# A change to a kernel

A Trainium2 kernel in raw Bass. Each change is traced through the code before it is run; then its result is given, and at the end why.

## The inputs

From the reference program:

~~~python
D_MODEL = 1024
BATCH = 1
SEQ = 256
DEPTH = 2
DEC_BATCH = 1
DEC_SEQ = 64
PAST_LEN = 256
CHUNK = 64
D_PLE = 256
N_ATT = (DEPTH + 1) // 2
N_REC = DEPTH // 2
HEAD_DIM = 64
FOX_HEADS = 8
Q_BLOCK = 128
SWA_HEADS = 8
SWA_KV_HEADS = 2
SWA_GROUP = SWA_HEADS // SWA_KV_HEADS
WINDOW = 128
WINDOW_CHUNKS = WINDOW // CHUNK
ML_HEADS = 4
ML_QK = 128
ML_V = 256
D_FF = 4096
CONV_W = 3
EPS = 1e-6
NEG = -1e30
ATT_SIZES = (FOX_HEADS * HEAD_DIM, FOX_HEADS * HEAD_DIM, FOX_HEADS * HEAD_DIM, FOX_HEADS, SWA_HEADS * HEAD_DIM, SWA_KV_HEADS * HEAD_DIM, SWA_KV_HEADS * HEAD_DIM)
REC_SIZES = (ML_HEADS * ML_QK, ML_HEADS * ML_QK, ML_HEADS * ML_V, ML_HEADS, ML_HEADS, ML_HEADS * ML_V)
ATT_IN = 3 * FOX_HEADS * HEAD_DIM + FOX_HEADS + SWA_HEADS * HEAD_DIM + 2 * SWA_KV_HEADS * HEAD_DIM
REC_IN = 2 * ML_HEADS * ML_QK + 2 * ML_HEADS * ML_V + 2 * ML_HEADS
ATT_OUT = (FOX_HEADS + SWA_HEADS) * HEAD_DIM
REC_OUT = ML_HEADS * ML_V
~~~

The reference program's inputs, by name, type and shape:

~~~text
x_prompt: float32 [1, 256, 1024]
x_sample: float32 [1, 64, 1024]
p_prompt: float32 [2, 1, 256, 256]
p_sample: float32 [2, 1, 64, 256]
cache_fox_k: float32 [1, 1, 256, 8, 64]
cache_fox_v: float32 [1, 1, 256, 8, 64]
cache_fox_logf: float32 [1, 1, 256, 8]
cache_swa_k: float32 [1, 1, 128, 2, 64]
cache_swa_v: float32 [1, 1, 128, 2, 64]
state_mlstm_c: float32 [1, 1, 4, 128, 256]
state_mlstm_n: float32 [1, 1, 4, 128]
state_mlstm_m: float32 [1, 1, 4]
state_ffn_conv: float32 [2, 1, 2, 4096]
ln_mix_pre: float32 [2, 1024]
ln_mix_post: float32 [2, 1024]
ln_ffn_pre: float32 [2, 1024]
ln_ffn_post: float32 [2, 1024]
w_att_in: float32 [1, 1024, 2312]
fox_fb: float32 [1, 8]
swa_sink: float32 [1, 8]
w_att_out: float32 [1, 1024, 1024]
w_rec_in: float32 [1, 1024, 3080]
rec_ig_b: float32 [1, 4]
rec_fg_b: float32 [1, 4]
rec_norm: float32 [1, 1024]
w_rec_out: float32 [1, 1024, 1024]
w_ffn_up: float32 [2, 1024, 8192]
ffn_conv_w: float32 [2, 3, 4096]
ffn_conv_b: float32 [2, 4096]
w_ffn_down: float32 [2, 4096, 1024]
w_ple: float32 [2, 256, 1024]
w_ple_gate: float32 [2, 1024, 1024]
~~~

## The kernel

This version passes the check below. Parts that the changes do not touch are left out, as marked.

~~~python
from contextlib import ExitStack
import concourse.bass as bass
from concourse import mybir
ACT = mybir.ActivationFunctionType
ALU = mybir.AluOpType
F32 = mybir.dt.float32
F32R = mybir.dt.float32r
X = mybir.AxisListType.X
P = 128
D = 1024
KT = D // P
TP, TS = 256, 64
T = TP + TS
# ... lines 14 to 16 left out
PAST = 256
HD = 64
NH = 8
MH, DK, DV = 4, 128, 256
EPS = 1e-6
NEG = -1e30
R = 4
TOK = [(0, 128), (128, 128), (256, 64)]
ATT_COLS = [P * j for j in range(12)] + [1544 + P * j for j in range(6)]
REC_COLS = [P * j for j in range(8)] + [2056 + P * j for j in range(8)] + [1024 + P * j for j in range(8)]
UNITS, at = {}, 0
for l, n_in in ((0, len(ATT_COLS)), (1, len(REC_COLS))):
    for name, n in ((f"in{l}", n_in), (f"out{l}", 8), (f"up{l}", 2 * FT), (f"down{l}", FT), (f"ple{l}", 2), (f"gate{l}", 8)):
        UNITS[name] = at
        at += n
N_UNITS = at
AHEAD = 3
# ... lines 34 to 55 left out
def recurrent_events():
# ... lines 57 to 61 left out
    for h in range(MH):
        halves = [("half", 18 + 2 * h + n // 2, n % 2) for n in range(4)] if h < MH - 1 else []
        out += [("vtok", h, t) for t in range(3)]
        for piece in (("chunk", h, 0), ("half",), ("chunk", h, 1), ("intra", h, 0), ("chunk", h, 2), ("half",), ("chunk", h, 3),
                      ("intra", h, 1), ("chunk", h, 4), ("intra", h, 2), ("half",), ("half",), ("heads", h)):
            if piece == ("half",):
                out += [halves.pop(0)] if halves else []
# ... lines 69 to 78 stand in the diff
        elif e[0] == "values" and e[1] % 6 == 0:
# ... lines 80 to 101 left out
NORMS = {f"{stage}{l}": 4 * l + i for l in range(2) for i, stage in enumerate(("mixpre", "mixpost", "ffnpre", "ffnpost"))}
def eights(stage, j):
    return 8 * (NORMS[stage] // 2) + j + 1
def encoder_step(nc, I, O):
    ctx = ExitStack()
    with ctx:
# ... lines 108 to 110 left out
        def sem(name):
            if name not in made:
                made[name] = ctx.enter_context(nc.semaphore(name))
            return made[name]
# ... lines 115 to 120 left out
        scr0 = base + 8 * T * 4
        scr1 = base + FT * T * 4 + 24 * T * 4
        OH, OL = FH[:, 0:8, :], FL[:, 24:32, :]
        cursor = [scr0]
        def scratch(name, shape, dt=F32):
            n = 4
            for s in shape[1:]:
                n *= s
            a = cursor[0]
            cursor[0] += (n + 31) // 32 * 32
            assert cursor[0] <= scr1, (name, cursor[0] - scr1)
            return nc_at(name, shape, dt, offset=a)
        xtok = scratch("xtok", [P, 3, D])
        petok = scratch("petok", [P, 2, 3, 256])
        prow = scratch("prow", [P, 2, P])
        nrow = scratch("nrow", [P, 2, P])
        pef = scratch("pef", [P, 4, T])
        wnr = scratch("wnr", [P, 2, KT, 8])
# ... lines 139 to 151 stand in the diff
        kdup = scratch("kdup", [P, 2, T])
# ... lines 153 to 156 left out
        kcs = scratch("kcs", [P, P])
# ... lines 158 to 160 left out
        FrowR = scratch("FrowR", [104, TP + PAST + TS], F32R)
# ... lines 162 to 168 left out
        cursor[0] = scr0
# ... lines 170 to 191 left out
        mix = sb("mix", [P, KT, T])
        sqb = sb("sqb", [P, KT, T])
# ... lines 194 to 201 left out
        diag = cv[:].rearrange("p s t -> p (s t)")[:, 0:3 * P].rearrange("p (t c) -> p t c", t=3)
        rstd = sb("rstd", [P, T])
        rstd2 = sb("rstd2", [P, T])
        PC = sb("PC", [P, 2, P])
        NC = sb("NC", [P, 2, P])
        cs = sb("cs", [P, 4, FT])
        csT = sb("csT", [P, P])
        peH = sb("peH", [P, 4, T], F32R)
        peL = sb("peL", [P, 4, T], F32R)
        wnH = sb("wnH", [P, 2, KT, 8], F32R)
        wnL = sb("wnL", [P, 2, KT, 8], F32R)
        ident = sb("ident", [P, P])
        ones = sb("ones", [P, P])
# ... lines 215 to 220 left out
        rcol = sb("rcol", [P, 3])
        bcol = sb("bcol", [8, 4])
        sgb = us
        bank = [ctx.enter_context(nc.psum_tensor(f"bank{i}", [P, 512], F32)) for i in range(8)]
        raw_landed = [sem(f"raw_landed{i}") for i in range(R)]
        hi_ready, lo_ready, unit_used = sem("hi_ready"), sem("lo_ready"), sem("unit_used")
        bank_done = [sem(f"bank_done{i}") for i in range(4)]
        def gid(name, i=0):
            return GROUPS[name, i]
        def gbank(g):
            return bank[g % 4]
        READ = {}
# ... lines 233 to 239 stand in the diff
            read_by(name, signal, n)
        for i in range(6):
            READ[gid("y", i)] = ("ytok", i + 1)
# ... lines 243 to 250 stand in the diff
        for l in range(2):
# ... lines 252 to 263 left out
        for gi in range(len(GROUPS)):
# ... lines 265 to 267 left out
        def bank_free(eng, g):
            if g >= 4:
                name, value = READ[g - 4]
                eng.wait_ge(sem(name), value)
        def bank_full(eng, g, it=0):
            signal, value = FULL[g]
            eng.wait_ge(signal, value + it)
# ... lines 275 to 288 left out
                eng.wait_ge(sem("sq"), 8 * NORMS[stage] + j + 1)
# ... lines 290 to 348 left out
        def _(pool):
# ... lines 350 to 363 left out
            par, ld_pe, ld_cache = sem("ld_par1"), sem("ld_pe"), sem("ld_cache")
# ... lines 365 to 367 left out
            for i, nm in enumerate(("ln_mix_pre", "ln_mix_post", "ln_ffn_pre", "ln_ffn_post")):
                pool.dma_start(nrow[64 + 8 * i:72 + 8 * i, 1, :], I[nm][1].rearrange("(j c) -> j c", c=P)).then_inc(par, 16)
            pool.dma_start(nrow[96:104, 1, :], I["rec_norm"][0].rearrange("(j c) -> j c", c=P)).then_inc(par, 16)
# ... lines 371 to 385 stand in the diff
            link(g.memset(Ub[0:64, 64:128], 0.0))
# ... lines 387 to 397 left out
            st = sem("stored")
            n_st = [0]
# ... lines 400 to 402 left out
            def inverse_rms(stage):
                pool.wait_ge(sem("ms"), NORMS[stage] + 1)
# ... lines 405 to 411 stand in the diff
                    pool.wait_ge(sem("post_odd"), k)
                    g.tensor_tensor(xT[:, j, :], xT[:, j, :], mix[:, j, :], ALU.add).then_inc(sem("x_odd"), 1)
# ... lines 414 to 420 stand in the diff
                    store(O["p_fox_logf"][0, 0].rearrange("(t p) h -> p t h", p=P), lftok[:, 0:2, :])
                    store(O["s_fox_logf"][0, 0], lftok[0:TS, 2, :])
# ... lines 423 to 433 left out
                else:
# ... lines 435 to 449 left out
                    store(O["p_ml_m"][0], mprev[0:1, 5, :])
# ... lines 451 to 460 stand in the diff
                        pool.wait_ge(sem(f"us{l}"), it * 2 + (s + 1))
                        g.tensor_tensor(fb[:, s, 0:TP], cv[:, s, 0:TP], us[:, s, 0:TP], ALU.mult)
                        g.tensor_tensor(fb[:, s, TP:T], cv[:, s, TP + 2:T + 2], us[:, s, TP:T], ALU.mult)
                        tail = gp[:, s, 192:324].rearrange("p (b r) -> p b r", b=2)[:, :, 64:66]
                        dst = cs[:, :, bass.ds(it * 2 + s, 1)].rearrange("p (b r) j -> p b (r j)", b=2)
# ... lines 466 to 473 left out
        def _(pe):
# ... lines 475 to 498 left out
            def stats(stage):
                for j in (0, KT - 1):
                    if j:
                        pe.wait_ge(sem("sq"), 8 * NORMS[stage] + KT)
                    else:
                        pe.wait_ge(sem("sq_added"), (KT - 2) * (NORMS[stage] + 1))
                    for t, c in enumerate((0, P, T - P)):
                        m = mmul(bank[4][:, t:t + 1], sqb[:, j, c:c + P], ones[:, 0:1], start=j == 0 and t == 0, stop=j > 0,
# ... lines 507 to 516 stand in the diff
                for t, (t0, n) in enumerate(TOK):
                    m = trans(gbank(gi)[:, t0:t0 + n], src(t, n)[:, col * P:(col + 1) * P], ident[0:n, 0:n])
# ... lines 519 to 536 stand in the diff
                pe.wait_ge(sem("narrow_split"), 1)
                out = gbank(gi)[0:8, 0:T]
                for k in range(KT):
                    mmul(out, wnH[:, l, k, :], hH[:, k, :], start=k == 0, stop=False)
                    mmul(out, wnH[:, l, k, :], hL[:, k, :], start=False, stop=False)
                    m = mmul(out, wnL[:, l, k, :], hH[:, k, :], start=False, stop=k == KT - 1)
                m.then_inc(bank_done[gi % 4], 1)
# ... lines 544 to 548 left out
            def input_attention():
                ahead([UNITS["in0"] + i for i in range(AHEAD)], [gid("in0", i) for i in range(AHEAD)], hH, hL,
# ... lines 551 to 577 stand in the diff
                for e in attention_events():
# ... lines 579 to 588 left out
            def turn_forget():
                pe.wait_ge(sem("lf_ready"), 1)
                for t, (t0, n) in enumerate(TOK):
                    m = trans(bank[5][0:n, t * 8:t * 8 + 8], lfz[:, 0, t0:t0 + n], ident[0:8, 0:8])
                m.then_inc(sem("lf_tr"), 1)
            def sum_forget():
                pe.wait_ge(sem("const2"), 1)
                pe.wait_ge(sem("lf_tok"), 1)
                L = [lftok[:, 0, :], lftok[:, 1, :], lftok[0:64, 2, :]]
                Cc = [clf[:, 0, :], clf[:, 1, :]]
                U, N1 = Ut[:], ones[:]
                def run_sum(out, terms):
                    for i, (a, b) in enumerate(terms):
                        m = mmul(out, a, b, start=i == 0, stop=i == len(terms) - 1)
                    return m
                run_sum(bank[6][:, 0:8], [(U, L[0])])
                run_sum(bank[6][:, 8:16], [(N1, L[0]), (U, L[1])])
                run_sum(bank[6][0:64, 16:24], [(N1[:, 0:64], Cc[0]), (N1[:, 0:64], Cc[1]), (Ut[0:64, 0:64], L[2])])
                run_sum(bank[7][0:8, 0:128], [(L[0], U)])
                run_sum(bank[7][0:8, 128:256], [(L[0], N1), (L[1], U)])
                run_sum(bank[5][0:8, 0:128], [(Cc[0], U)])
                run_sum(bank[5][0:8, 128:256], [(Cc[0], N1), (Cc[1], U)])
                run_sum(bank[5][0:8, 256:320], [(Cc[0], N1[:, 0:64]), (Cc[1], N1[:, 0:64]), (L[2], Ut[0:64, 0:64])]).then_inc(sem("F_sums"), 1)
# ... lines 612 to 616 left out
                pe.wait_ge(sem("in_read0"), 12 if kind < 2 else 18)
# ... lines 618 to 626 left out
                    pe.wait_ge(sem("in_read0"), 18)
# ... lines 628 to 777 left out
            for l in range(2):
# ... lines 779 to 782 left out
                for i in range(8):
                    gi = gid(f"out{l}", i)
                    bank_free(pe, gi)
                    unit(UNITS[f"out{l}"] + i, gbank(gi)[:, 0:T], OH, OL,
                         hook=(lambda k: pe.wait_ge(sem(f"o_lo{l}"), k + 1)) if i == 0 else None)
                stats(f"mixpost{l}")
                spread_rms(f"mixpost{l}")
                u0, g0 = UNITS[f"up{l}"], gid(f"up{l}", 0)
                ahead(range(u0, u0 + AHEAD), range(g0, g0 + AHEAD), hH, hL,
                      lambda k: pe.wait_ge(sem("h_lo"), eights(f"ffnpre{l}", k)))
                stats(f"ffnpre{l}")
                bank_free(pe, g0 + 3)
# ... lines 795 to 801 left out
                for i in range(8):
# ... lines 803 to 807 left out
                    if i == 0:
                        gi = gid(f"cs{l}", 0)
                        bank_free(pe, gi)
                        trans(gbank(gi)[:, 0:P], cs[:].rearrange("p a j -> p (a j)"), ident[:]).then_inc(bank_done[gi % 4], 1)
                stats(f"ffnpost{l}")
                for i in range(8):
                    if i == 3:
                        spread_rms(f"ffnpost{l}")
                    gi = gid(f"ple{l}", i)
                    bank_free(pe, gi)
                    u = UNITS[f"ple{l}"] + i // 4
# ... lines 819 to 847 left out
        def _(act):
# ... lines 849 to 856 stand in the diff
            act.dma_start(wnr[:, 1], I["w_rec_in"][0][:, 2048:2056].rearrange("(k p) c -> p k c", p=P)).then_inc(sem("ld_narrow"), 16)
            def hi(u, it=None):
                if it is None:
                    if u >= N_UNITS:
                        return
                    act.wait_ge(raw_landed[u % R], 16 * (u // R + 1))
                    if u >= R:
                        act.wait_ge(unit_used, u - R + 1)
                else:
                    act.wait_ge(raw_landed[u % R], it * 16 + 16 * (u // R + 1))
                    act.wait_ge(unit_used, it * 4 + (u - R + 1))
                A(wh[:, u % R, :], raw[:, u % R, :], ACT.Copy).then_inc(hi_ready, 1)
# ... lines 869 to 874 stand in the diff
                n = TOK[t][1]
                bank_full(act, gi)
                dst = (Vtok, Ktok, Stok)[kind]
# ... lines 878 to 898 left out
            def o_hi(j):
                gi = gid("o", j)
                bank_full(act, gi)
                A(OH[:, j, :], gbank(gi)[:, 0:T], ACT.Copy).then_inc(sem("o_hi0"), 1)
            def input_attention():
# ... lines 904 to 931 stand in the diff
# ... lines 932 to 943 left out
            def input_recurrent():
# ... lines 945 to 948 left out
                for e in recurrent_events():
# ... lines 950 to 1009 left out
                    elif name == "heads":
                        for v in range(2):
# ... lines 1012 to 1018 stand in the diff
# ... lines 1019 to 1021 left out
# ... lines 1022 to 1030 stand in the diff
                act.wait_ge(sem(f"scratch_out{l}"), 1)
                u0 = UNITS[f"up{l}"]
# ... lines 1033 to 1045 left out
                u0 = UNITS[f"down{l}"]
                for i in range(8):
                    for q in range(4):
# ... lines 1049 to 1056 stand in the diff
                    bank_full(act, gi)
                    A(sqb[:, i, :], gbank(gi)[:, 0:T], ACT.Copy).then_inc(sem(f"ple_sb{l}"), 1)
# ... lines 1059 to 1066 stand in the diff
                x_hi(0)
                ple_copy(6)
# ... lines 1069 to 1091 left out
        def _(dve):
            V = nc.vector
            def lo(u, it=None):
                if it is None:
                    if u >= N_UNITS:
                        return
                    dve.wait_ge(hi_ready, u + 1)
                else:
                    dve.wait_ge(hi_ready, it * 4 + (u + 1))
                V.tensor_tensor(wl[:, u % R, :], raw[:, u % R, :], wh[:, u % R, :].bitcast(F32), ALU.subtract).then_inc(lo_ready, 1)
            def prenorm_lo(stage, l, j, col):
                dve.wait_ge(sem("h_hi"), eights(stage, j))
                V.scalar_tensor_tensor(out=hL[:, j, :], in0=xT[:, j, :], scalar=NC[:, l, col + j:col + j + 1],
                                       in1=hH[:, j, :].bitcast(F32), op0=ALU.mult, op1=ALU.subtract).then_inc(sem("h_lo"), 1)
            def mean_square(stage):
                dve.wait_ge(sem("sq_sum"), NORMS[stage] + 1)
                V.tensor_scalar(ms[:], bank[4][:, 0:3], 1.0 / D, EPS, ALU.mult, ALU.add).then_inc(sem("ms"), 1)
# ... lines 1109 to 1127 stand in the diff
                        low(j - 2)
# ... lines 1129 to 1132 left out
            def scaled(l, i, dst, rows=slice(0, P), factor=None, src_rows=None, last=True, name=None):
                sr = src_rows or rows
                src = gbank(gid(name or f"in{l}", i))[sr, 0:T]
                if factor is None:
                    ins = V.tensor_tensor(dst, src, rstd[sr, :], ALU.mult)
                else:
                    ins = V.scalar_tensor_tensor(out=dst, in0=src, scalar=factor, in1=rstd[sr, :], op0=ALU.mult, op1=ALU.mult)
# ... lines 1140 to 1142 left out
            def narrow(l, z):
                bank_full(dve, gid(f"narrow{l}", 0))
# ... lines 1145 to 1150 stand in the diff
                V.scalar_tensor_tensor(out=z[:, k, :], in0=z[:, 0, :], scalar=-1.0, in1=z[:, 0, :], op0=ALU.mult, op1=ALU.max)\
                    .then_inc(sem("lf_abs" if l == 0 else "mlf_abs"), 1)
                V.tensor_scalar(z[:, 2 if l == 0 else 1, :], z[:, 0, :], 0.0, None, ALU.min).then_inc(s, 1)
            def in0_read(i):
                bank_full(dve, gid("in0", i))
                if i < 4:
                    scaled(0, i, mix[:, i, :], factor=HD ** -0.5)
                elif i < 8:
                    scaled(0, i, kT[:, i - 4, :])
                elif i < 12:
                    scaled(0, i, sqb[:, i - 8, :])
                elif i < 16:
                    scaled(0, i, mix[:, i - 8, :], factor=HD ** -0.5)
                elif i == 16:
                    for half in range(2):
                        for g in range(2):
                            scaled(0, i, kdup[64 * half:64 * half + 64, g, :], src_rows=slice(64 * g, 64 * g + 64), last=False)
                    scaled(0, i, kplain[:])
                else:
                    scaled(0, i, sqb[:, 4, :])
# ... lines 1171 to 1193 left out
            def o_lo(j):
# ... lines 1195 to 1213 stand in the diff
                                wnH[:].rearrange("p a b c -> p (a b c)").bitcast(F32), ALU.subtract).then_inc(sem("narrow_split"), 1)
                mean_square("mixpre0")
# ... lines 1216 to 1271 stand in the diff
                        if e[1]:
# ... lines 1273 to 1282 left out
            def input_recurrent():
# ... lines 1284 to 1329 left out
                    link(V.tensor_tensor(fl["t0"], fl["bt"], fl["mu"], ALU.add))
# ... lines 1331 to 1349 left out
                for e in recurrent_events():
                    name, a = e[0], e[1:]
# ... lines 1352 to 1358 stand in the diff
                        if i:
# ... lines 1360 to 1443 left out
            for l in range(2):
# ... lines 1445 to 1450 left out
                dve.wait_ge(sem(f"mix_{l}"), 8)
# ... lines 1452 to 1458 stand in the diff
                    for s in range(2):
# ... lines 1460 to 1462 left out
                        V.tensor_copy(gp[:, s, 258:260], hist)
# ... lines 1464 to 1470 stand in the diff
                                                   in1=cv[:, s, :], op0=ALU.mult, op1=ALU.add).then_inc(sem(f"conv{l}"), 1)
# ... lines 1472 to 1474 left out
                        V.tensor_tensor(us[:, s, :], gbank(gu)[:, 0:T], rstd[:], ALU.mult).then_inc(sem(f"us{l}"), 1)
                        lo(u0 + 2 * s + 1 + R, it)
# ... lines 1477 to 1484 stand in the diff
                dve.wait_ge(sem(f"mixf_{l}"), 8)
# ... lines 1486 to 1519 left out
    arrays, ins = {}, {}
# ... lines 1521 to 1523 left out
        ins[name] = nc.dram_tensor(f"in_{name}", a.shape, F32, kind="ExternalInput").ap()
# ... lines 1525 to 1528 left out
~~~

## The check

Each version is built for the chip and then run in the instruction-level simulator with its race detector on. The run must end, and the outputs must be finite and agree with the reference within bounds. A version can fail by a data race, a semaphore race, a deadlock, NaN or inf, wrong values, a read of memory that it has not written, or a refusal by the build. The simulator fills memory that was never written with NaN and refuses most reads of bytes that still belong to an earlier tile.

## Change 1, to the kernel above

~~~diff
--- before.py
+++ after.py
@@ -69,10 +69,13 @@
             else:
                 out.append(piece)
     return out
+TURNS_AT = {4: [("par", 2), ("par", 3)], 5: [("pe", 0), ("pe", 1)], 6: [("narrow0", 0)], 7: [("pe", 2), ("pe", 3)],
+            8: [("cache", 0), ("cache", 1)], 9: [("cache", 2), ("cache", 3)], 11: [("cache", 4)]}
 def group_order():
-    o = [("par", 0), ("par", 1)] + [("x", j) for j in range(KT)] + [("in0", i) for i in range(4)]
-    o += [("par", 2), ("par", 3)] + [("pe", i) for i in range(4)] + [("cache", i) for i in range(5)]
-    o += [("in0", 4), ("in0", 5), ("narrow0", 0)] + [("in0", i) for i in range(6, 12)] + [("tok", t) for t in range(3)]
+    o = [("x", j) for j in range(4)] + [("par", 1)] + [("x", j) for j in range(4, KT)] + [("par", 0)] + [("in0", i) for i in range(4)]
+    for i in range(4, 12):
+        o += TURNS_AT.get(i, []) + [("in0", i)]
+    o += [("tok", t) for t in range(3)]
     for e in attention_events():
         if e[0] == "half" and e[2] == 0:
             o.append(("in0", e[1]))
@@ -139,13 +142,14 @@
         kcache = scratch("kcache", [P, 2, 512])
         startup_end = cursor[0]
         cursor[0] = scr0
+        Frow = scratch("Frow", [NH, TP + PAST + TS])
+        lfz = scratch("lfz", [NH, 3, T])
         kcT = scratch("kcT", [P, 4, PAST])
         kcdup = scratch("kcdup", [P, 2, P])
+        assert cursor[0] <= scr0 + 3 * D * 4
         Ktok = scratch("Ktok", [P, 3, 512])
         Vtok = scratch("Vtok", [P, 3, 512])
         Stok = scratch("Stok", [P, 3, 256])
-        Frow = scratch("Frow", [NH, TP + PAST + TS])
-        lfz = scratch("lfz", [NH, 3, T])
         PT = scratch("PT", [P, 4, 384])
         cursor[0] = max(cursor[0], startup_end)
         kT = scratch("kT", [P, 4, T])
@@ -233,7 +237,9 @@
         def read_by(name, signal, n, first=1):
             for i in range(n):
                 READ[gid(name, i)] = (signal, first + i)
-        for name, signal, n in (("x", "x_in", 8), ("par", "par_in", 4), ("pe", "pe_f", 4), ("cache", "cache_read", 5), ("in0", "in_read0", 18),
+        for n, i in enumerate((1, 0, 2, 3)):
+            READ[gid("par", i)] = ("par_in", n + 1)
+        for name, signal, n in (("x", "x_in", 8), ("pe", "pe_f", 4), ("cache", "cache_read", 5), ("in0", "in_read0", 18),
                                 ("narrow0", "narrow_step0", 1), ("tok", "tok_read", 9), ("o", "o_lo0", 8), ("in1", "in_read1", 24),
                                 ("narrow1", "narrow_step1", 1), ("ktok", "ktok_read", 3), ("vtok", "vtok_read", 12), ("intra", "Y", 12),
                                 ("heads", "mo_f", 8)):
@@ -243,8 +249,8 @@
         for l in range(2):
             for name, signal, n in (("cs", "csT", 1), ("ple", "ple_sb", 8), ("gate", "sigm", 8)):
                 read_by(f"{name}{l}", f"{signal}{l}", n)
-            read_by(f"out{l}", "sq", 8, 8 * NORMS[f"mixpost{l}"] + 1)
-            read_by(f"down{l}", "sq", 8, 8 * NORMS[f"ffnpost{l}"] + 1)
+            read_by(f"out{l}", f"mix_{l}", 8)
+            read_by(f"down{l}", f"mixf_{l}", 8)
             for i in range(2 * FT):
                 READ[gid(f"up{l}", i)] = (("us" if i % 2 else "gp") + str(l), i // 2 + 1)
         FULL, uses = {}, [0] * 4
@@ -371,15 +377,15 @@
             for l in range(2):
                 pool.dma_start(petok[:, l, 0:2, :], I["p_prompt"][l, 0].rearrange("(t p) d -> p t d", p=P)).then_inc(ld_pe, 16)
                 pool.dma_start(petok[0:TS, l, 2, :], I["p_sample"][l, 0]).then_inc(ld_pe, 16)
+            pool.dma_start(bcol[:, 0:1], I["fox_fb"].rearrange("a h -> h a"), allow_slow_non_contiguous=True).then_inc(sem("ld_bias"), 16)
+            pool.dma_start(bcol[0:4, 1:2], I["rec_ig_b"].rearrange("a h -> h a"), allow_slow_non_contiguous=True).then_inc(sem("ld_bias"), 16)
+            pool.dma_start(bcol[4:8, 1:2], I["rec_fg_b"].rearrange("a h -> h a"), allow_slow_non_contiguous=True).then_inc(sem("ld_bias"), 16)
             pool.dma_start(kcache[:], I["cache_fox_k"][0, 0].rearrange("(t p) h d -> p t (h d)", p=P)).then_inc(ld_cache, 16)
             pool.dma_start(vcache[:], I["cache_fox_v"][0, 0].rearrange("(t p) h d -> p t (h d)", p=P)).then_inc(ld_cache, 16)
             pool.dma_start(kcs[:], I["cache_swa_k"][0, 0].rearrange("p h d -> p (h d)")).then_inc(ld_cache, 16)
             pool.dma_start(vcs[:], I["cache_swa_v"][0, 0].rearrange("p h d -> p (h d)")).then_inc(ld_cache, 16)
             pool.dma_start(clf[:], I["cache_fox_logf"][0, 0].rearrange("(t p) h -> p t h", p=P)).then_inc(ld_cache, 16)
             pool.dma_start(sinkb[:], I["swa_sink"][0:1, :].to_broadcast([P, NH])).then_inc(ld_cache, 16)
-            pool.dma_start(bcol[:, 0:1], I["fox_fb"].rearrange("a h -> h a"), allow_slow_non_contiguous=True).then_inc(ld_cache, 16)
-            pool.dma_start(bcol[0:4, 1:2], I["rec_ig_b"].rearrange("a h -> h a"), allow_slow_non_contiguous=True).then_inc(ld_cache, 16)
-            pool.dma_start(bcol[4:8, 1:2], I["rec_fg_b"].rearrange("a h -> h a"), allow_slow_non_contiguous=True).then_inc(ld_cache, 16)
             link(g.memset(Ut[:], 1.0))
             link(g.affine_select(out=Ut[:], in_=Ut[:], compare_op=ALU.is_ge, fill=0.0, base=0, pattern=[[1, P]], channel_multiplier=-1))
             link(g.tensor_copy(Ub[:], Ut[:]))
@@ -405,7 +411,7 @@
                 g.tensor_tensor(rcol[:], ms[:], cst[:, 2:5], ALU.pow).then_inc(sem("rcol"), 1)
             def post_odd(stage):
                 inverse_rms(stage)
-                pool.wait_ge(sem("rstd"), NORMS[stage] + 1)
+                pool.wait_ge(sem("rms_copied"), NORMS[stage] // 2 + 1)
                 for j in range(1, KT, 2):
                     k = 4 * (NORMS[stage] // 2) + j // 2 + 1
                     g.tensor_tensor(mix[:, j, :], mix[:, j, :], rstd2[:], ALU.mult).then_inc(sem("post_odd"), 1)
@@ -414,7 +420,7 @@
             inverse_rms("mixpre0")
             for l in range(2):
                 if l == 0:
-                    pool.wait_ge(ld_cache, 16 * 9)
+                    pool.wait_ge(ld_cache, 16 * 6)
                     store(O["s_swa_k"][0, 0, 0:64].rearrange("p h d -> p (h d)"), kcs[64:128, :])
                     store(O["s_swa_v"][0, 0, 0:64].rearrange("p h d -> p (h d)"), vcs[64:128, :])
                     pool.wait_ge(sem("lf_tok"), 1)
@@ -451,10 +457,10 @@
                     store(O["s_ml_m"][0], mz[0:1, 3, 0:4])
                 add_squares(pool, g, f"mixpost{l}")
                 post_odd(f"mixpost{l}")
+                pool.wait_ge(st, 16 * n_st[0])
+                pool.sem_inc(sem(f"scratch_out{l}"), 1)
                 add_squares(pool, g, f"ffnpre{l}")
                 inverse_rms(f"ffnpre{l}")
-                pool.wait_ge(st, 16 * n_st[0])
-                pool.sem_inc(sem(f"scratch_out{l}"), 1)
                 with pool.Fori(0, FT // 2) as it:
                     for s in range(2):
                         pool.wait_ge(sem(f"gelu{l}"), it * 2 + (s + 1))
@@ -507,10 +513,10 @@
                                  skip_group_check=True)
                 m.then_inc(sem("sq_sum"), 1)
             def spread_rms(stage):
-                pe.wait_ge(sem("diag"), NORMS[stage] + 1)
-                mmul(bank[5][:, 0:P], ones[:], diag[:, 0, :], start=True, stop=True)
-                mmul(bank[5][:, P:2 * P], ones[:], diag[:, 1, :], start=True, stop=True)
-                mmul(bank[5][:, TP:T], ones[:], diag[:, 2, 64:128], start=True, stop=True).then_inc(sem("rms_rows"), 1)
+                for t, (t0, n) in enumerate(TOK):
+                    pe.wait_ge(sem("diag"), 3 * NORMS[stage] + t + 1)
+                    m = mmul(bank[5][:, t0:t0 + n], ones[:], diag[:, t, P - n:P], start=True, stop=True)
+                m.then_inc(sem("rms_rows"), 1)
             def rms_at(stage, at):
                 return lambda k: spread_rms(stage) if k == at else None
             def turn_rows(gi, n_rows, src, col):
@@ -519,18 +525,22 @@
                 m.then_inc(bank_done[gi % 4], 1)
             pe.wait_ge(sem("const"), 1)
             pe.wait_ge(sem("const_step"), 3)
-            def parameters(l):
-                pe.wait_ge(sem(f"ld_par{l}"), 16 * (7 + l))
-                for i, (rows, n) in enumerate(((prow, P), (nrow, 96 + 8 * l))):
-                    gi = gid("par", 2 * l + i)
-                    bank_free(pe, gi)
-                    trans(gbank(gi)[:, 0:n], rows[0:n, l, :], ident[0:n, 0:n]).then_inc(bank_done[gi % 4], 1)
-            parameters(0)
+            def parameters(i):
+                l, rows = i // 2, (prow, nrow)[i % 2]
+                n = (P, 96 + 8 * l)[i % 2]
+                gi = gid("par", i)
+                bank_free(pe, gi)
+                trans(gbank(gi)[:, 0:n], rows[0:n, l, :], ident[0:n, 0:n]).then_inc(bank_done[gi % 4], 1)
             pe.wait_ge(sem("ld_x"), 48)
             for j in range(KT):
                 gi = gid("x", j)
                 bank_free(pe, gi)
                 turn_rows(gi, T, lambda t, n: xtok[0:n, t, :], j)
+                if j == 3:
+                    pe.wait_ge(sem("ld_norms0"), 16 * 5)
+                    parameters(1)
+            pe.wait_ge(sem("ld_par0"), 16 * 2)
+            parameters(0)
             def narrow(l):
                 gi = gid(f"narrow{l}", 0)
                 bank_free(pe, gi)
@@ -551,27 +561,33 @@
                       lambda k: pe.wait_ge(sem("h_lo"), eights("mixpre0", k)))
                 stats("mixpre0")
                 in_unit(0, 3, rms_at("mixpre0", 6))
-                parameters(1)
-                pe.wait_ge(sem("ld_pe"), 64)
-                for i in range(4):
-                    gi = gid("pe", i)
-                    bank_free(pe, gi)
-                    turn_rows(gi, T, lambda t, n: petok[0:n, i // 2, t, :], i % 2)
-                pe.wait_ge(sem("ld_cache"), 16 * 9)
-                for j in range(5):
-                    gi = gid("cache", j)
-                    bank_free(pe, gi)
-                    for t in range(2 if j < 4 else 1):
-                        m = trans(gbank(gi)[:, t * P:(t + 1) * P], kcache[:, t, j * P:(j + 1) * P] if j < 4 else kcs[:], ident[:])
-                    m.then_inc(bank_done[gi % 4], 1)
                 for i in range(4, 12):
+                    for kind, j in TURNS_AT.get(i, []):
+                        if kind == "narrow0":
+                            narrow(0)
+                            continue
+                        if kind == "par":
+                            if j == 2:
+                                pe.wait_ge(sem("ld_par1"), 16 * 8)
+                            parameters(j)
+                            continue
+                        gi = gid(kind, j)
+                        bank_free(pe, gi)
+                        if kind == "pe":
+                            if j == 0:
+                                pe.wait_ge(sem("ld_pe"), 64)
+                            turn_rows(gi, T, lambda t, n: petok[0:n, j // 2, t, :], j % 2)
+                        else:
+                            if j == 0:
+                                pe.wait_ge(sem("ld_cache"), 16 * 6)
+                            for t in range(2 if j < 4 else 1):
+                                m = trans(gbank(gi)[:, t * P:(t + 1) * P], kcache[:, t, j * P:(j + 1) * P] if j < 4 else kcs[:], ident[:])
+                            m.then_inc(bank_done[gi % 4], 1)
+                    if i == 8:
+                        turn_forget()
+                    elif i == 10:
+                        sum_forget()
                     in_unit(0, i)
-                    if i == 5:
-                        narrow(0)
-                    elif i == 7:
-                        turn_forget()
-                    elif i == 9:
-                        sum_forget()
                 for t in range(3):
                     turn_tok(t)
                 pe.wait_ge(sem("F_rows"), 1)
@@ -849,8 +865,8 @@
             A = nc.scalar.activation
             par = sem("ld_par0")
             for i, nm in enumerate(("ln_mix_pre", "ln_mix_post", "ln_ffn_pre", "ln_ffn_post")):
-                act.dma_start(nrow[64 + 8 * i:72 + 8 * i, 0, :], I[nm][0].rearrange("(j c) -> j c", c=P)).then_inc(par, 16)
-            act.dma_start(nrow[0:64, 0, :], I["state_ffn_conv"][0, 0].rearrange("r (j c) -> (r j) c", c=P)).then_inc(par, 16)
+                act.dma_start(nrow[64 + 8 * i:72 + 8 * i, 0, :], I[nm][0].rearrange("(j c) -> j c", c=P)).then_inc(sem("ld_norms0"), 16)
+            act.dma_start(nrow[0:64, 0, :], I["state_ffn_conv"][0, 0].rearrange("r (j c) -> (r j) c", c=P)).then_inc(sem("ld_norms0"), 16)
             act.dma_start(prow[0:96, 0, :], I["ffn_conv_w"][0].rearrange("t (j c) -> (t j) c", c=P)).then_inc(par, 16)
             act.dma_start(prow[96:128, 0, :], I["ffn_conv_b"][0].rearrange("(j c) -> j c", c=P)).then_inc(par, 16)
             act.dma_start(wnr[:, 0], I["w_att_in"][0][:, 1536:1544].rearrange("(k p) c -> p k c", p=P)).then_inc(sem("ld_narrow"), 16)
@@ -869,6 +885,9 @@
             def prenorm(l, j, col):
                 A(hH[:, j, :], xT[:, j, :], ACT.Copy, scale=NC[:, l, col + j:col + j + 1]).then_inc(sem("h_hi"), 1)
                 A(sqb[:, j, :], xT[:, j, :], ACT.Square).then_inc(sem("sq"), 1)
+            def rms_for_pool(stage):
+                act.wait_ge(sem("rms_rows"), NORMS[stage] + 1)
+                A(rstd2[:], bank[5][:, 0:T], ACT.Copy).then_inc(sem("rms_copied"), 1)
             def tok_copy(i):
                 kind, t = i // 3, i % 3
                 gi = gid("tok", i)
@@ -904,28 +923,29 @@
                 for j in range(KT):
                     act.wait_ge(sem("x_in"), j + 1)
                     if j == 0:
-                        act.wait_ge(sem("par_in"), 2)
+                        act.wait_ge(sem("par_in"), 1)
                     prenorm(0, j, 64)
+                hi(AHEAD)
                 act.wait_ge(sem("ld_narrow"), 32)
                 A(wnH[:].rearrange("p a b c -> p (a b c)"), wnr[:].rearrange("p a b c -> p (a b c)"), ACT.Copy).then_inc(sem("narrow_hi"), 1)
                 act.wait_ge(sem("const2"), 1)
                 for r0 in range(0, P, 32):
                     ins = A(selR[r0:r0 + 8, :], ident[0:8, 0:8], ACT.Copy)
                 ins.then_inc(sem("sel"), 1)
-                for i in range(4):
+                for i in range(12):
+                    if i == 11:
+                        act.wait_ge(sem("Frow"), 1)
+                        A(FrowR[0:8, :], Frow[:], ACT.Copy)
+                        A(FrowR[64:72, :], Frow[:], ACT.Copy).then_inc(sem("Frow_hi"), 1)
                     hi(i + R)
-                act.wait_ge(sem("pe_f"), 4)
-                A(peH[:].rearrange("p a t -> p (a t)"), pef[:].rearrange("p a t -> p (a t)"), ACT.Copy).then_inc(sem("pe_hi"), 1)
-                for i in range(4, 12):
-                    hi(i + R)
+                    if i == 8:
+                        act.wait_ge(sem("pe_f"), 4)
+                        A(peH[:].rearrange("p a t -> p (a t)"), pef[:].rearrange("p a t -> p (a t)"), ACT.Copy).then_inc(sem("pe_hi"), 1)
                     if i == 6:
                         act.wait_ge(sem("lf_abs"), 1)
                         A(lfz[:, 1, :], lfz[:, 1, :], ACT.Exp, scale=-1.0).then_inc(sem("lf_exp"), 1)
                         act.wait_ge(sem("lf_exp"), 1)
                         A(lfz[:, 1, :], lfz[:, 1, :], ACT.Ln, bias=cst[0:8, 1:2]).then_inc(sem("lf_ln"), 1)
-                act.wait_ge(sem("Frow"), 1)
-                A(FrowR[0:8, :], Frow[:], ACT.Copy)
-                A(FrowR[64:72, :], Frow[:], ACT.Copy).then_inc(sem("Frow_hi"), 1)
                 for t in range(3):
                     tok_copy(t)
                 for e in attention_events():
@@ -1012,7 +1032,7 @@
                             j = 2 * a[0] + v
                             act.wait_ge(sem("mo_f"), j + 1)
                             A(OH[:, j, :], obuf[:, v, :], ACT.Copy).then_inc(sem("o_hi1"), 1)
-            for u in range(R):
+            for u in range(AHEAD):
                 hi(u)
             for l in range(2):
                 if l == 0:
@@ -1022,9 +1042,10 @@
                 for i in range(8):
                     gi = gid(f"out{l}", i)
                     bank_full(act, gi)
+                    A(sqb[:, i, :], gbank(gi)[:, 0:T], ACT.Square).then_inc(sem("sq"), 1)
                     A(mix[:, i, :], gbank(gi)[:, 0:T], ACT.Copy, scale=NC[:, l, 72 + i:73 + i]).then_inc(sem(f"mix_{l}"), 1)
-                    A(sqb[:, i, :], gbank(gi)[:, 0:T], ACT.Square).then_inc(sem("sq"), 1)
                     hi(UNITS[f"out{l}"] + i + R)
+                rms_for_pool(f"mixpost{l}")
                 for j in range(KT):
                     x_added(act, f"mixpost{l}", j)
                     prenorm(l, j, 80)
@@ -1049,8 +1070,8 @@
                         if q == 3:
                             gi = gid(f"down{l}", i)
                             bank_full(act, gi)
+                            A(sqb[:, i, :], gbank(gi)[:, 0:T], ACT.Square).then_inc(sem("sq"), 1)
                             A(mix[:, i, :], gbank(gi)[:, 0:T], ACT.Copy, scale=NC[:, l, 88 + i:89 + i]).then_inc(sem(f"mixf_{l}"), 1)
-                            A(sqb[:, i, :], gbank(gi)[:, 0:T], ACT.Square).then_inc(sem("sq"), 1)
                         hi(u0 + 4 * i + q + R)
                 def ple_copy(i):
                     gi = gid(f"ple{l}", i)
@@ -1059,8 +1080,10 @@
                 def x_hi(i):
                     x_added(act, f"ffnpost{l}", i)
                     A(OH[:, i, :], xT[:, i, :], ACT.Copy).then_inc(sem(f"xs_hi{l}"), 1)
-                for i in range(4):
+                for i in range(3):
                     ple_copy(i)
+                rms_for_pool(f"ffnpost{l}")
+                ple_copy(3)
                 hi(UNITS[f"ple{l}"] + R)
                 ple_copy(4)
                 ple_copy(5)
@@ -1109,19 +1132,18 @@
             def rms_diagonal(stage):
                 dve.wait_ge(sem("rcol"), NORMS[stage] + 1)
                 for t in range(3):
-                    ins = V.tensor_scalar(diag[:, t, :], ident[:], rcol[:, t:t + 1], None, ALU.mult)
-                ins.then_inc(sem("diag"), 1)
-            def rms_rows(stage, dst):
+                    V.tensor_scalar(diag[:, t, :], ident[:], rcol[:, t:t + 1], None, ALU.mult).then_inc(sem("diag"), 1)
+            def rms_rows(stage):
                 dve.wait_ge(sem("rms_rows"), NORMS[stage] + 1)
-                V.tensor_copy(dst[:], bank[5][:, 0:T]).then_inc(sem("rstd"), 1)
-                dve.wait_ge(sem("rstd"), NORMS[stage] + 1)
+                V.tensor_copy(rstd[:], bank[5][:, 0:T]).then_inc(sem("rstd"), 1)
+                dve.wait_ge(sem("rstd"), NORMS[stage] // 2 + 1)
             def postnorm(stage, low):
                 mean_square(stage)
                 rms_diagonal(stage)
-                rms_rows(stage, rstd2)
+                dve.wait_ge(sem("rms_rows"), NORMS[stage] + 1)
                 k0 = 4 * (NORMS[stage] // 2)
                 for j in range(0, KT, 2):
-                    V.tensor_tensor(mix[:, j, :], mix[:, j, :], rstd2[:], ALU.mult).then_inc(sem("post_even"), 1)
+                    V.tensor_tensor(mix[:, j, :], mix[:, j, :], bank[5][:, 0:T], ALU.mult).then_inc(sem("post_even"), 1)
                     dve.wait_ge(sem("post_even"), k0 + j // 2 + 1)
                     V.tensor_tensor(xT[:, j, :], xT[:, j, :], mix[:, j, :], ALU.add).then_inc(sem("x_even"), 1)
                     if j:
@@ -1145,6 +1167,8 @@
                 s = sem(f"narrow_step{l}")
                 scaled(l, 0, z[:, 0, :], rows=slice(0, 8), last=False, name=f"narrow{l}").then_inc(s, 1)
                 dve.wait_ge(s, 1)
+                if l == 0:
+                    dve.wait_ge(sem("ld_bias"), 48)
                 V.tensor_scalar(z[:, 0, :], z[:, 0, :], bcol[:, l:l + 1], None, ALU.add).then_inc(s, 1)
                 dve.wait_ge(s, 2)
                 k = 1 if l == 0 else 2
@@ -1195,19 +1219,26 @@
                 dve.wait_ge(sem("o_hi0"), j + 1)
                 V.tensor_tensor(OL[:, j, :], gbank(gid("o", j))[:, 0:T], OH[:, j, :].bitcast(F32), ALU.subtract).then_inc(sem("o_lo0"), 1)
             def input_attention():
-                for u in range(R):
-                    lo(u)
-                for i, dst in enumerate((PC, NC)):
+                def par_in(i):
                     bank_full(dve, gid("par", i))
-                    n = (P, 96)[i]
-                    V.tensor_copy(dst[:, 0, 0:n], gbank(gid("par", i))[:, 0:n]).then_inc(sem("par_in"), 1)
-                for j in range(KT):
+                    n = (P, 96 + 8 * (i // 2))[i % 2]
+                    V.tensor_copy((PC, NC)[i % 2][:, i // 2, 0:n], gbank(gid("par", i))[:, 0:n]).then_inc(sem("par_in"), 1)
+                def x_in(j):
                     gi = gid("x", j)
                     bank_full(dve, gi)
                     V.tensor_copy(xT[:, j, :], gbank(gi)[:, 0:T]).then_inc(sem("x_in"), 1)
-                    if j:
-                        prenorm_lo("mixpre0", 0, j - 1, 64)
-                prenorm_lo("mixpre0", 0, 7, 64)
+                for j in range(4):
+                    x_in(j)
+                par_in(1)
+                for j in range(4, 7):
+                    lo(j - 4)
+                    x_in(j)
+                    prenorm_lo("mixpre0", 0, j - 4, 64)
+                x_in(7)
+                par_in(0)
+                for j in range(3, 8):
+                    prenorm_lo("mixpre0", 0, j, 64)
+                lo(AHEAD)
                 add_squares(dve, V, "mixpre0")
                 dve.wait_ge(sem("narrow_hi"), 1)
                 V.tensor_tensor(wnL[:].rearrange("p a b c -> p (a b c)"), wnr[:].rearrange("p a b c -> p (a b c)"),
@@ -1216,56 +1247,58 @@
                 lo(4)
                 rms_diagonal("mixpre0")
                 lo(5)
-                rms_rows("mixpre0", rstd)
+                rms_rows("mixpre0")
                 in0_read(0)
                 in0_read(1)
                 in0_read(2)
                 lo(6)
                 in0_read(3)
                 lo(7)
-                for i, dst in enumerate((PC, NC)):
-                    bank_full(dve, gid("par", 2 + i))
-                    n = (P, 104)[i]
-                    V.tensor_copy(dst[:, 1, 0:n], gbank(gid("par", 2 + i))[:, 0:n]).then_inc(sem("par_in"), 1)
-                for i in range(4):
-                    bank_full(dve, gid("pe", i))
-                    V.tensor_copy(pef[:, i, :], gbank(gid("pe", i))[:, 0:T]).then_inc(sem("pe_f"), 1)
-                for j in range(4):
-                    bank_full(dve, gid("cache", j))
-                    V.tensor_copy(kcT[:, j, :], gbank(gid("cache", j))[:, 0:PAST]).then_inc(sem("cache_read"), 1)
-                gi = gid("cache", 4)
-                bank_full(dve, gi)
-                for half in range(2):
-                    for g in range(2):
-                        ins = V.tensor_copy(kcdup[64 * half:64 * half + 64, g, :], gbank(gi)[64 * g:64 * g + 64, 0:P])
-                ins.then_inc(sem("cache_read"), 1)
-                dve.wait_ge(sem("pe_hi"), 1)
-                V.tensor_tensor(peL[:].rearrange("p a t -> p (a t)"), pef[:].rearrange("p a t -> p (a t)"),
-                                peH[:].rearrange("p a t -> p (a t)").bitcast(F32), ALU.subtract).then_inc(sem("pe_split"), 1)
-                dve.wait_ge(sem("pe_split"), 1)
                 for i in range(4, 12):
-                    in0_read(i)
-                    lo(i + R)
-                    if i == 5:
-                        narrow(0, lfz)
-                    elif i == 6:
+                    for kind, j in TURNS_AT.get(i, []):
+                        if kind == "narrow0":
+                            narrow(0, lfz)
+                            continue
+                        if kind == "par":
+                            par_in(j)
+                            continue
+                        gi = gid(kind, j)
+                        bank_full(dve, gi)
+                        if kind == "pe":
+                            V.tensor_copy(pef[:, j, :], gbank(gi)[:, 0:T]).then_inc(sem("pe_f"), 1)
+                        elif j < 4:
+                            V.tensor_copy(kcT[:, j, :], gbank(gi)[:, 0:PAST]).then_inc(sem("cache_read"), 1)
+                        else:
+                            for half in range(2):
+                                for g in range(2):
+                                    ins = V.tensor_copy(kcdup[64 * half:64 * half + 64, g, :], gbank(gi)[64 * g:64 * g + 64, 0:P])
+                            ins.then_inc(sem("cache_read"), 1)
+                    if i == 7:
                         dve.wait_ge(sem("lf_ln"), 1)
                         dve.wait_ge(sem("narrow_step0"), 3)
                         V.tensor_tensor(lfz[:, 0, :], lfz[:, 2, :], lfz[:, 1, :], ALU.subtract).then_inc(sem("lf_ready"), 1)
-                    elif i == 7:
+                    elif i == 8:
                         dve.wait_ge(sem("lf_tr"), 1)
                         V.tensor_copy(lftok[:, 0:2, :], bank[5][:, 0:16].rearrange("p (t h) -> p t h", t=2))
                         V.tensor_copy(lftok[0:64, 2, :], bank[5][0:64, 16:24]).then_inc(sem("lf_tok"), 1)
                     elif i == 9:
+                        dve.wait_ge(sem("pe_hi"), 1)
+                        V.tensor_tensor(peL[:].rearrange("p a t -> p (a t)"), pef[:].rearrange("p a t -> p (a t)"),
+                                        peH[:].rearrange("p a t -> p (a t)").bitcast(F32), ALU.subtract).then_inc(sem("pe_split"), 1)
+                        dve.wait_ge(sem("pe_split"), 1)
+                    elif i == 10:
                         dve.wait_ge(sem("F_sums"), 1)
                         V.tensor_copy(Ftok[:, 0:2, :], bank[6][:, 0:16].rearrange("p (t h) -> p t h", t=2))
                         V.tensor_copy(Ftok[0:64, 2, :], bank[6][0:64, 16:24])
                         V.tensor_scalar(Frow[:, 0:256], bank[7][0:8, 0:256], -1.0, None, ALU.mult)
                         V.tensor_scalar(Frow[:, 256:576], bank[5][0:8, 0:320], -1.0, None, ALU.mult).then_inc(sem("Frow"), 1)
-                dve.wait_ge(sem("Frow_hi"), 1)
-                dve.wait_ge(sem("sel"), 1)
-                V.tensor_tensor(FrowR[32:40, :], Frow[:], FrowR[0:8, :].bitcast(F32), ALU.subtract)
-                V.tensor_tensor(FrowR[96:104, :], Frow[:], FrowR[64:72, :].bitcast(F32), ALU.subtract).then_inc(sem("F_rows"), 1)
+                    elif i == 11:
+                        dve.wait_ge(sem("Frow_hi"), 1)
+                        dve.wait_ge(sem("sel"), 1)
+                        V.tensor_tensor(FrowR[32:40, :], Frow[:], FrowR[0:8, :].bitcast(F32), ALU.subtract)
+                        V.tensor_tensor(FrowR[96:104, :], Frow[:], FrowR[64:72, :].bitcast(F32), ALU.subtract).then_inc(sem("F_rows"), 1)
+                    in0_read(i)
+                    lo(i + R)
                 for e in attention_events():
                     if e[0] == "scores":
                         scores_moved(e[1])
@@ -1352,7 +1385,7 @@
                     if name == "unit":
                         i = a[0]
                         if i == 1:
-                            rms_rows("mixpre1", rstd)
+                            rms_rows("mixpre1")
                             in1_read(0)
                         elif i == 0:
                             lo(u0 + R)
@@ -1452,7 +1485,8 @@
                 postnorm(f"mixpost{l}", lambda j: prenorm_lo(f"ffnpre{l}", l, j, 80))
                 mean_square(f"ffnpre{l}")
                 rms_diagonal(f"ffnpre{l}")
-                rms_rows(f"ffnpre{l}", rstd)
+                lo(UNITS[f"up{l}"] + R)
+                rms_rows(f"ffnpre{l}")
                 dve.wait_ge(sem(f"scratch_out{l}"), 1)
                 u0, g0 = UNITS[f"up{l}"], gid(f"up{l}", 0)
                 with dve.Fori(0, FT // 2) as it:
@@ -1464,7 +1498,6 @@
                         bank_full(dve, ga, it * 4)
                         V.tensor_tensor(gp[:, s, 2:258], gbank(ga)[:, 0:TP], rstd[:, 0:TP], ALU.mult)
                         V.tensor_tensor(gp[:, s, 260:324], gbank(ga)[:, TP:T], rstd[:, TP:T], ALU.mult).then_inc(sem(f"gp{l}"), 1)
-                        lo(u0 + 2 * s + R, it)
                         dve.wait_ge(sem(f"cv{l}"), it * 2 + (s + 1))
                         for tap in (1, 0):
                             V.scalar_tensor_tensor(out=cv[:, s, :], in0=gp[:, s, tap:tap + T + 2], scalar=PC[:, l, bass.ds(j + 32 * tap, 1)],
@@ -1477,8 +1510,10 @@
                         dve.wait_ge(sem(f"f_hi{l}"), it * 2 + (s + 1))
                         V.tensor_tensor(FL[:, bass.ds(j, 1), :].rearrange("p a t -> p (a t)"), fb[:, s, :],
                                         FH[:, bass.ds(j, 1), :].rearrange("p a t -> p (a t)").bitcast(F32), ALU.subtract).then_inc(sem(f"f_lo{l}"), 1)
+                        lo(u0 + 2 * s + 2 + R, it)
                 for i in range(32):
-                    lo(UNITS[f"down{l}"] + i + R)
+                    if i:
+                        lo(UNITS[f"down{l}"] + i + R)
                     if i == 4:
                         bank_full(dve, gid(f"cs{l}", 0))
                         V.tensor_copy(csT[:], gbank(gid(f"cs{l}", 0))[:, 0:P]).then_inc(sem(f"csT{l}"), 1)
~~~

### Trace

1. Hunks in order.
- `TURNS_AT`, `group_order`: order of groups on banks 0-3.
- Scratch: `Frow`, `lfz` move to `scr0`, with an assert of 3*D*4 bytes.
- READ: `par` in order 1,0,2,3; `out`/`down` now released by `mix_l`/`mixf_l`.
- Pool DMAs: three `bcol` loads move to `ld_bias`; `ld_cache` drops from 9 to 6.
- Pool `post_odd` waits `rms_copied`; `scratch_out` is raised earlier.
- PE: `spread_rms` per t, `parameters(i)`, interleaved turns.
- ACT: `ld_norms0`, `rms_for_pool`, new startup order, `sq` before `mix`.
- DVE: `diag` counted by three, `rms_rows` only into `rstd`, `postnorm` reads bank 5, `ld_bias` wait, new startup order, `lo` shifted in the up loop.

2. Group numbers: x0-3 = 0-3, par1 = 4, x4-7 = 5-8, par0 = 9, in0 0-3 = 10-13, par2/3 = 14/15, in0-4 = 16, pe0/1 = 17/18, in0-5 = 19, narrow0 = 20, in0-6 = 21, pe2/3 = 22/23, in0-7 = 24, cache0/1 = 25/26, in0-8 = 27, cache2/3 = 28/29, in0-9 = 30, in0-10 = 31, cache4 = 32, in0-11 = 33. PE issues x0..3, `parameters(1)`, x4..7, `parameters(0)`, units 0-3, then each turn list before `in_unit(0, i)`: the same order. DVE drains in that order too. x7 (8) needs par1, `par_in` >= 1; in0-3 (13) needs par0, `par_in` >= 2. DVE runs `par_in(1)` and then `par_in(0)`, so both counts name the right reader.

3. Can startup deadlock? DVE `lo(0..2)` need `hi(0..2)`, which ACT runs before the prenorms. `lo(AHEAD)` is `lo(3)`; ACT's `hi(AHEAD)` follows prenorm 7, which needs `x_in` 8, already issued. At i=6 ACT's `hi(10)` needs unit 6 used. PE's unit 6 needs group 17 (pe0), read by DVE at i=5. DVE's `narrow` gives `lf_abs`, ACT gives `lf_ln`, DVE consumes it at i=7.
At i=8 PE waits `lf_ready` (DVE i=7), then DVE waits `lf_tr`. ACT's `pe_f` >= 4 at i=8 is met at DVE i=7; DVE waits `pe_hi` at i=9. At i=10 PE's `sum_forget` waits `lf_tok` (DVE i=8). ACT's `Frow` wait at i=11 is fed at DVE i=10, and `Frow_hi` precedes ACT's `hi(15)`, which DVE needs only afterwards. No cycle.

4. Bank 5 at startup: DVE copies mixpre0's rows into `rstd` before `lf_ready`, so `turn_forget` overwrites only read data. `sum_forget` waits `lf_tok`, after DVE's read of columns 0-23. `clf` is covered by PE's `ld_cache` wait of 96 at cache 0.

5. Does the new scratch order hit live data? `Frow` 2304 + `lfz` 3840 + `kcT` 4096 + `kcdup` 1024 = 11264 bytes, within 12288, so all lie over `xtok`, whose PE reads ended before DVE's `x_in` 8. `Ktok` is [11264,17408), `Vtok` [17408,23552), `Stok` [23552,26624). They lie over the tail of `xtok`, `petok`, `prow`, `nrow`, `pef`, `wnr` and the head of `kcache`. Their writer is ACT's `tok_copy`, after `bank_full` of tok. PE waits `in_read0` >= 12 for kinds 0 and 1, which DVE raises after `pe_split` at i=9. The `pef` and `wnr` reads precede that; PE's own `kcache` and `petok` reads come earlier in PE order. `PT` still starts at 26624, and the total is unchanged. Closed.

6. DMA counts: `ld_norms0` gets four norms plus the conv state, 5*16. `ld_par0` keeps two, 2*16. `ld_par1` is waited at 8*16, as before for l=1. `ld_bias` is 48 from three loads, awaited before `bcol` is first read. `ld_cache` has six loads and 96 at both printed waits. The Trainium skill's DMA page says only the full increment means landed; each printed wait is for the full sum.

7. Semaphores of the norms: `diag` rises by 3 per stage, and PE waits 3*NORMS+t+1. `rstd` now rises only at stages 0, 2, 4, 6, and NORMS//2+1 gives 1, 2, 3, 4. `rms_copied` rises at 1, 3, 5, 7, and NORMS//2+1 gives 1, 2, 3, 4. `spread_rms` slices are the old ones: for t=2, `P - n` is 64.

8. `mix` now comes after `Square`, so `mix_l` is the last read of the bank and a correct release. Pool's `mix` updates follow `rms_copied`, which ACT raises after its eight `mix` writes. Rewriting `rstd2` is safe: ACT's `x_added` calls follow Pool's previous uses before the next `rms_for_pool`.

9. Bank 5 in the postnorm has two new readers: ACT's `A(rstd2[:], bank[5][:, 0:T], ACT.Copy)` and DVE's `V.tensor_tensor(mix[:, j, :], mix[:, j, :], bank[5][:, 0:T], ALU.mult)`. Both wait the same `rms_rows` value. One PSUM input on DVE is legal. The next PE write follows both: `diag` comes after DVE's postnorm, and `stats` needs ACT's later `sq`.
Are the two reads ordered with each other? No printed line does it. The Trainium skill's PSUM page says a ScalarE read beside a VectorE read of one bank and quadrant raises a collision on the chip. So the change carries a silicon hazard. No write is concurrent with either read, so the bytes are stable and it is no read/write race; whether the check reports two reads is not shown.

10. Up loop: `lo(up+R)` is taken before, then offsets R+1..R+4 per trip. At it=15, s=1, the last is u0+64+R, which is down unit 0 + R when FT is 32, and `if i:` skips that one. No unit is lost or doubled. Slots stay u % 4, and `hi_ready` is awaited exactly.
Does the early `lo(up+R)` hang? It needs ACT's `hi(up+R)`, whose unit 0 use is in PE's `ahead`. ACT passes `scratch_out` first, which Pool now raises before `inverse_rms`. The position of ACT's `hi` within lines 1033-1045 is left out; if it came after a wait for `gp`, this would hang. The printed lines show no such wait.

11. `scratch_out` still follows `pool.wait_ge(st, 16 * n_st[0])` with every store issued, and the moved `add_squares` and `inverse_rms` work on squares and `rcol`, not on scratch.

12. Weighing: group order, counts, aliasing and the `lo` shift all close. Riskiest is the pair of unordered bank 5 reads: it would be met first, as B, if the check counts two reads as a bank conflict. Next is the unseen place of `hi(up+R)`. For memory contents, `rms_rows` orders both readers after PE's writes, and later `diag` and `sq` waits protect the next overwrite. The forecast is a pass with modest confidence.

Verdict before the run: it passes the check (chance of passing: 57 in 100).

### Result

The version failed with a data race.

~~~text
PsumBankConflict: PSUM bank conflict (core 0): Activation READ(bank5) and the earlier DVE READ(bank5) both use PSUM bank 5, partitions 0-31, and nothing orders them: the earlier instruction is DVE instruction #291 and engine Activation is only synchronized with DVE instructions through #290.
Prior Instruction I-8281 : DVE TensorTensor wait:S[rms_rows]>=2 out=[dt.float32@mix_set:[[2560, 128], [1, 320]]] in=[dt.float32@mix_set:[[2560, 128], [1, 320]], dt.float32@bank5_set:[[512, 128], [1, 320]]] op=AluOpType.mult  update:S[post_even]++1
Current Instruction I-6730 : ACT Activation wait:S[rms_rows]>=2 out=[dt.float32@rstd2_set:[[320, 128], [1, 320]]] in=[dt.float32@bank5_set:[[512, 128], [1, 320]], 0, 1, 0] func=ActivationFunctionType.Copy  update:S[rms_copied]++1
  Fi
~~~

## Trying a fix

Step 9 found it: ACT's `rstd2` copy (I-6730) and DVE's first `mix` multiply (I-8281, instruction #291) both read bank 5 on `rms_rows` >= 2 alone. A repair can order them; a DVE wait on `rms_copied` in `postnorm` covers every such stage. The message is cut.

~~~diff
--- before.py
+++ after.py
@@ -1142,4 +1142,5 @@
                 rms_diagonal(stage)
                 dve.wait_ge(sem("rms_rows"), NORMS[stage] + 1)
+                dve.wait_ge(sem("rms_copied"), NORMS[stage] // 2 + 1)
                 k0 = 4 * (NORMS[stage] // 2)
                 for j in range(0, KT, 2):
~~~

DVE's bank 5 reads now follow ACT's copy; `rms_copied` reaches 1 to 4 at the four postnorm stages. No cycle is added: ACT's printed work before each copy needs only units and groups that PE finishes before `rms_rows`. The next copy follows DVE's next `diag`, so the count is safe. The main remaining risk is the early `lo(UNITS[f"up{l}"] + R)`, which hangs if ACT's left-out `hi` follows a `gp` wait. Chance of passing: 77 in 100.

The patched version passed the check.

The pass confirms that ordering ACT's read before DVE's cures the fault; the patched version was not run on a chip. DVE still reads bank 5 directly but gives up its overlap with ACT's copy. The feared `lo` hang did not occur; that `hi` is left out. The forecast's "needs only units and groups" is false: `hi` also waits `raw_landed`, whose loads stand in left-out lines. No hunk of change 1 was proven alone.

## Why change 1 failed

The rule comes from the check's message and the Trainium skill's PSUM page: two engines on one bank and 32-partition quadrant must be ordered, reads against reads included. Before the change DVE alone read bank 5 there, through `rms_rows(stage, rstd2)`, and Pool waited `rstd`.

On a chip the hazard is real if the reads overlap: the page measured such collisions, with error 1004 and mostly wrong data. This kernel was not run there.

The trace in hindsight. Step 9 cited the collision rule and then let the pair go with "the bytes are stable and it is no read/write race". The printed check does not say whether two reads of one bank count, but the skill page includes reads against reads. Together with the shared `rms_rows` wait, that made a data race the better forecast. Step 12 repeats the slip by ranking the pair as riskiest and still forecasting a pass.

Step 9's "The next PE write follows both" holds, but it orders PE against the readers and not the readers with each other.

Step 10's conditional hang over `hi(up+R)` did not occur in the patched version, which keeps those lines.

To carry over. When a change lets two engines access one PSUM bank, two reads included, check that something orders the accesses or that they touch different quadrants; a shared wait on the producer does not order them.
